# A change to a kernel

A Trainium2 kernel in raw Bass. Each change is traced through the code before it is run; then its result is given, and at the end why.

## The inputs

From the reference program:

~~~python
D_MODEL = 1024
BATCH = 1
SEQ = 256
DEPTH = 1
HEAD_DIM = 64
MIX_WIDTH = D_MODEL
A_WIDTH = MIX_WIDTH // 2
B_WIDTH = MIX_WIDTH - A_WIDTH
A_HEADS = A_WIDTH // HEAD_DIM
B_HEADS = B_WIDTH // (2 * HEAD_DIM)
DIL_PATTERNS = ((128, 1), (512, 4), (2048, 16))
BAND_BLOCK = 128
Q_BLOCK = 128
N_EXPERTS = 32
TOP_K = 4
D_FF = D_MODEL
SWIGLU_LIMIT = 7.0
SWIGLU_ALPHA = 1.702
MOE_BLOCK = 128
RMS_EPS = 1e-6
ATTN_SCALE = HEAD_DIM ** -0.5
IN_SIZES = (A_WIDTH, A_WIDTH, A_WIDTH, B_WIDTH, B_WIDTH, B_WIDTH)
IN_WIDTH = sum(IN_SIZES)
IN_SPLITS = tuple(int(v) for v in np.cumsum(IN_SIZES)[:-1])
DEPTH_2 = 2
GRID_W = 64
CTX_LEN = 256
N_Q_HEADS = 8
N_KV_HEADS = 2
GQA_GROUP = N_Q_HEADS // N_KV_HEADS
HEAD_DIM_2 = 128
ATTN_WIDTH = N_Q_HEADS * HEAD_DIM_2
KV_WIDTH = N_KV_HEADS * HEAD_DIM_2
ROPE_THETA = 10000.0
ROPE_FREQS = HEAD_DIM_2 // 4
ATTN_SCALE_2 = 1.0 / math.sqrt(HEAD_DIM_2)
GMLP_WIDTH = D_MODEL
GMLP_GROUPS = 4
GMLP_GROUP_DIM = GMLP_WIDTH // GMLP_GROUPS
def setup_inputs(seed=0):
    out = dict(first_inputs(seed))
    for name, value in second_inputs(seed + 1).items():
        if name != "x":
            out[name + "_2"] = value
    return out
def setup_inputs(seed=0):
    import zlib
    import numpy as np
    out = dict(_drawn_inputs(seed))
    spreads = {}
    factors = {'norm1_g': 2.817,
     'a_q_norm_g': 8.0,
     'a_k_norm_g': 8.0,
     'b_q_norm_g': 5.135,
     'b_k_norm_g': 4.755,
     'lambda_q1': 8.0,
     'lambda_q2': 2.914,
     'diff_norm_g': 4.555,
     'b_router': 4.59,
     'b_gate_up': 8.0,
     'b_down': 8.0,
     'ctx_2': 3.116,
     'q_norm_g_2': 8.0,
     'k_norm_g_2': 8.0,
     'conv_b_2': 7.909,
     'conv_norm_b_2': 8.0}
    for name, (base, spread) in spreads.items():
        noise = np.random.default_rng([zlib.crc32(name.encode()), seed]).standard_normal(out[name].shape)
        drawn = base * np.exp(spread * noise) if base else spread * noise
        out[name] = jnp.asarray(drawn.astype(out[name].dtype))
    for name, factor in factors.items():
        out[name] = (out[name] * factor).astype(out[name].dtype)
    return out
~~~

## The kernel

This version passes the check below. Parts that the changes do not touch are left out, as marked.

~~~python
from contextlib import ExitStack, contextmanager
import numpy as np
import concourse.bass as bass
from concourse import mybir
F32 = mybir.dt.float32
I32 = mybir.dt.int32
U32 = mybir.dt.uint32
ALU = mybir.AluOpType
ACT = mybir.ActivationFunctionType
AX = mybir.AxisListType.X
P = 128
D = 1024
KD = D // P
SEQ = 256
# ... lines 15 to 17 left out
NE, TOPK = 32, 4
# ... lines 19 to 25 left out
CPE = 12
# ... lines 27 to 32 left out
TAPS = 31
PADT = TAPS // 2
SEGW = SEQ + 2 * PADT
# ... lines 36 to 49 left out
HEAVY = ([("cg", k) for k in range(KD)] + [("qkv", i) for i in range(6)] + [("gu", i) for i in range(4)]
# ... lines 51 to 56 left out
def _place():
# ... lines 58 to 60 left out
    after = {("cg", 0): [("h", 3)], ("gu", 0): [("turn", 5)], ("qkv", 4): [("turn", 0)], ("qkv", 5): [("turn", 2)],
# ... lines 62 to 79 left out
        w = PLACES[w]
        now = 10 * e + MOMENT[w]
        ready = lambda s: all(done.get(d, now) <= now - (14 if s == ("mu",) else 2) for d in after.get(s, []))
        if w in "AB":
            slots = 2 * (NBLK - START) - 1
            quota = -(-(2 * (e - START) + (w == "B")) * len(HEAVY) // (slots + 2))
            if heavy and ready(heavy[0]) and len(HEAVY) - len(heavy) < quota:
                place[e, w] = heavy.pop(0)
                done[place[e, w]] = now
        else:
            for s in light:
                if ready(s):
                    light.remove(s)
                    place[e, w] = s
                    done[s] = now
                    break
    assert not heavy and not light, (heavy, light)
    return place
# ... lines 98 to 103 stand in the diff
    def put(name, n, dram=None):
        nonlocal c, d
        CH[name] = c
        c += n
        if dram is None:
            DRAM[name] = d
            d += n
        else:
            DRAM[name] = dram
    put("w_in", 12)
    put("pair", 2 * PAIRG)
    put("w_out", 4)
    put("pair2", 2 * PAIRL)
    CH["moe"] = c
    DRAM["moe"] = d
    d += NE * CPE
    CX = d
    d += len(HEAVY)
    for e in range(NBLK):
        for ci in range(CPE):
# ... lines 124 to 130 stand in the diff
                put(("cx", PLACE[e, w]), 1, CX + HEAVY.index(PLACE[e, w]))
    CH["after_moe"] = c
    DRAM["after_moe"] = d
    for l in range(LAYERS):
        put(("cg", l), 8)
        put(("gu", l), 4)
        put(("gv", l), 4)
        for br in ("gmlp", "attn", "conv"):
            if br == "attn":
                put(("qkv", l), 6)
            for n in range(2):
                put(("gate", br, l, n), 2)
                put(("out", br, l, n), 2)
        put(("w_out", l), 4)
        for h in range(2):
            put(("ff1", l, h), 8)
            put(("ff2", l, h), 8)
    CH["total"] = c
    DRAM["total"] = d
_plan()
COL = {}
def _cols():
    c = 0
    def put(name, n):
        nonlocal c
        COL[name] = c
        c += n
    put("cond", 24)
    put("b_ada", 48)
    put("norm1", 8)
    put("norm2", 8)
    put("qk_a", 2)
    put("qk_b", 2)
    put("diff", 1)
    for l in range(LAYERS):
        for n, w in (("ada_b", 48), ("mix_pre", 8), ("mix_post", 8), ("gmlp_norm", 8), ("conv_b", 8),
                     ("conv_g", 8), ("conv_nb", 8), ("ffn_pre", 8), ("ffn_post", 8), ("conv_w", TAPS * 8)):
            put((n, l), w)
# ... lines 169 to 172 left out
def _cst():
    c = 0
    for name, n in (("ident", 128), ("ones", 128), ("tri", 128), ("iota", 2 * CAP), ("iotae", NE), ("index", 1), ("lane", 1), ("fold", 32), ("pairsel", 2), ("cos", 128),
# ... lines 176 to 182 left out
class Signals:
    def __init__(self, nc, ctx, known, per):
        self.nc, self.ctx, self.known, self.per = nc, ctx, known, per
        self.sems, self.count, self.marks, self.newper = {}, {}, {}, {}
        self.tag, self.i, self.prefix, self.asked = None, None, "", -1
    def sem(self, name):
        if name not in self.sems:
            self.sems[name] = self.ctx.enter_context(self.nc.semaphore(name))
        return self.sems[name]
    def mark(self, name, *keys, inc=1):
        name = self.prefix + name
        self.count[name] = self.count.get(name, 0) + inc
        for key in keys:
            assert (self.prefix, key) not in self.marks, key
            self.marks[self.prefix, key] = (name, self.count[name], self.tag)
        return self.sem(name), inc
    def at(self, key, lag=0):
        found = self.known.get((self.prefix, key)) or self.known.get(("", key))
        if found is None:
            assert not self.known, key
            return self.sem("unknown"), 1
        name, v, tag = found
        step, trips = self.per.get((tag, name), (0, 1))
        if tag is not None and tag == self.tag:
            v -= lag * step
            assert v >= 1, (key, v)
            return self.sem(name), self.i * step + v
        return self.sem(name), v + step * (trips - 1)
    def last(self, name):
        name = self.prefix + name
        if self.tag is None:
            return self.sem(name), self.count[name]
        return self.sem(name), self.i * self.per.get((self.tag, name), (1, 1))[0] + self.count[name]
    @contextmanager
    def loop(self, eng, tag, trips):
        start = dict(self.count)
        self.tag = self.prefix + tag
# ... lines 220 to 228 left out
def build(nc, args, known, per):
    stream, mods_d, mods2_d, cols_d, rows_d, cst_d, x_d, ctx_d, ws_d, wr_d, bd_d, bgu_d, out_d = args
    with ExitStack() as ctx:
        def sb(name, shape, dt=F32):
            return ctx.enter_context(nc.sbuf_tensor(name, shape, dt))
# ... lines 234 to 238 left out
        x = sb("x", [P, TT, D])
        mod = sb("mod", [P, 48])
        modb = sb("modb", [P, 2, 48])
        aff = sb("aff", [P, 8, KD])
        cond = sb("cond", [P, 24])
        stats = sb("stats", [P, NSTAT])
        area = sb("area", [P, AREA])
        flag = sb("flag", [P, 2], I32)
        idx = sb("idx", [P, TT + 1, 8], U32)
        row_at = sb("row_at", [P, TT * TOPK], U32)
        slot_at = sb("slot_at", [P, 2], U32)
        ps = ctx.enter_context(nc.psum_tensor("ps", [P, 8, 512], F32))
        rows_h = nc.dram_tensor("input_rows", (2 * SEQ, 512), F32).ap()
        rows_y = nc.dram_tensor("expert_rows", (STORED * CAP, D), F32).ap()
        K = Signals(nc, ctx, known, per)
        mark, at, last = K.mark, K.at, K.last
        landed = [K.sem(f"weights_landed{s}") for s in range(RING)]
        inputs_stored = K.sem("input_rows_stored")
        inputs_came = [K.sem(f"input_rows_came{s}") for s in range(2)]
# ... lines 258 to 263 stand in the diff
        def v(off, *shape):
            n = int(np.prod(shape))
            assert off + n <= AREA, (off, n)
            ap = area[:, off:off + n]
            if len(shape) == 2:
                ap = ap.rearrange("p (a b) -> p a b", a=shape[0])
            if len(shape) == 3:
                ap = ap.rearrange("p (a b c) -> p a b c", a=shape[0], b=shape[1])
            return ap
        stat_at = {}
        stat_n = [0]
        def stat(key, n=1):
            if isinstance(key, tuple) and key[-1] in ("ms", "rt", "rstd"):
                key = key[:-1] + ("ssq",)
            if key not in stat_at:
                stat_at[key] = stat_n[0]
                stat_n[0] += n
                assert stat_n[0] <= NSTAT, stat_n
            return stats[:, stat_at[key]:stat_at[key] + n]
# ... lines 283 to 287 left out
        B1 = 2048
# ... lines 289 to 321 left out
        pick = v(B1 + 13269, TT, NE)
        gpick = v(B1 + 13333, TT, NE)
        eqb = v(B1 + 13397, TT, NE)
        gateT = v(B1 + 13461, SEQ)
        counts = v(B1 + 13717, NE)
        most = v(B1 + 13749, 8)
        came = [v(at_, D) for at_ in (25088, 26112, 18880, 19904)]
        gate2h = v(20928, 512)
        at_row = v(22704, TT, TOPK, NE)
        at_slot = v(22960, TT, TOPK)
        kept = v(22968, TT, TOPK)
        dgy = v(B1 + 2048, KD, P)
        gate2b = v(B1 + 3072, D)
        wr = v(23808, KD, NE)
        bdn = v(24064, D)
        mods = v(25088, 2, KD * MODW)
        def sums_at(e):
            return [m // MODG for m, at_ in enumerate(MOD_AT) if at_ is not None and at_ in ((e - 1, 1), (e, 0)) and m % MODG == MODG - 1]
# ... lines 340 to 350 stand in the diff
        def landing(m):
            n = m - LATE if m < HALF else m - HALF
            return (middle_landed if m < HALF else later_landed)[m % 2], 16 * (1 + n // 2)
        part2l = con("distB", 2 * MODC * P).rearrange("p (s n) -> p s n", s=2)
        part2lt = con("distB", MODC * P, 2 * MODC * P)
        hTc = v(B1 + 2048, KD, SEQ)
        gvc = v(B1 + 13760, TT, D)
        mergedc = v(B1 + 13760, KD, SEQ)
        glpc = v(18880, KD, SEGW)
        prc = v(21680, 512)
        ptc = v(22192, TT, SEQ)
        rsc = v(21680, SEQ)
        uTc = v(27136, KD, SEQ)
        tqc = v(27136, 4, 512)
        yc = v(27136, TT, D)
        qTc = v(29184, KD, SEQ)
        xnc = v(29184, TT, D)
        dgc = v(29184, KD, P)
# ... lines 369 to 372 left out
        def cvp(m):
            return v(21168 if m == 0 else 18880 + 2 * SEGW * (m - 1), 2, SEQ)
# ... lines 375 to 381 left out
        glp = v(10240, KD, 2, SEGW)
# ... lines 383 to 398 left out
        spill_landed = [K.sem(f"spill_weights_landed{s}") for s in range(RING)]
# ... lines 400 to 410 left out
        def _(pe):
# ... lines 412 to 429 left out
            def chunk(c):
                if c > K.asked:
                    pe.wait_ge(landed[c % RING], 16 * (c // RING + 1))
                    K.asked = c
                return ring[:, c % RING]
            def closed(ins, key, c, last_of_chunk, last_of_group):
                if last_of_chunk:
                    ins.then_inc(*mark("weights_used", ("chunk", c), *([("full", key)] if last_of_group else [])))
                elif last_of_group:
                    ins.then_inc(*mark("product_full", ("full", key)))
            def features(first, kgs, rhs, n, key, j0=0, nb=4, ready=None):
                for j in range(nb):
                    b = claim("acc", (key, j0 + j))
                    for k in range(4 * kgs):
                        if ready and j == 0:
                            pe.wait_ge(*at(ready[k]))
                        w = chunk(first + k // 4)
# ... lines 447 to 449 left out
            def tokens(first, kgs, lhs, tiles, key, ready=None, then=None):
                for t in range(tiles):
                    b = claim("acc", (key, t))
                    for k in range(4 * kgs):
                        if ready and t == 0:
                            pe.wait_ge(*at(ready[k]))
                        w = chunk(first + k // 4)
# ... lines 457 to 460 left out
            def close_sums(key, chunks, b):
                for m, g in enumerate(chunks):
# ... lines 463 to 482 left out
            for g in range(3):
                tokens(CH["w_in"] + 2 * g, 2, lambda k, t: hT1[:, k, t * P:(t + 1) * P], TT, ("proj", g),
# ... lines 485 to 487 left out
            def later_products():
                for g in range(3, 6):
                    for t in range(TT):
                        key = (("proj", g), t)
                        b = claim("side", key)
                        for k in range(KD):
                            c = CH["w_in"] + 2 * g + k // 4
                            w = chunk(c)
# ... lines 496 to 499 left out
            def pair_products():
                for n in range(PAIRG + PAIRL):
                    b = claim("side", ("pair", n))
                    pe.wait_ge(*at("condb"))
                    for k in range(KD):
                        c = (CH["pair"] + 2 * n if n < PAIRG else CH["pair2"] + 2 * (n - PAIRG)) + k // 4
                        w = chunk(c)
# ... lines 507 to 516 left out
            def fold_pair(n):
# ... lines 518 to 523 left out
                for j in range(4):
                    i = mm(ps[:, b, c0 + 2 * j:c0 + 2 * j + 2], pairb[n][:, j * P:(j + 1) * P], con("pairsel", 2), start=True, stop=True)
# ... lines 526 to 572 left out
            for k in range(KD):
                turn(lambda t: o1[:, t, k * P:(k + 1) * P], ("oT", k), TT, ["oA" if k < 4 else "oB"])
            for g in range(2):
                features(CH["w_out"] + 2 * g, 2, lambda k: hT1[:, k, :], SEQ, "mix", 4 * g,
                         ready=None if g else [("drained", ("oT", k)) for k in range(KD)])
# ... lines 578 to 626 left out
            def context_heavy(step, second):
# ... lines 628 to 630 left out
                if step == ("cg", 0):
# ... lines 632 to 636 left out
                n = CH["cx", step]
                w = chunk(n).rearrange("p a (b n) -> p (a b) n", n=SEQ)
# ... lines 639 to 648 left out
                ins.then_inc(*mark("weights_used", ("chunk", n), ("full", key)))
# ... lines 650 to 692 left out
                if kind in ("mu", "var"):
                    pe.wait_ge(*at(("C", "cv") if kind == "mu" else ("C", "cvsq")))
                    for k in range(KD):
                        ins = mm(ps[:, b, 0:SEQ], ones, cvc(k) if kind == "mu" else uTc[:, k, :], start=(k == 0), stop=(k == KD - 1))
                    ins.then_inc(*mark("mixed_full", ("full", key)))
                if kind == "bc":
                    pe.wait_ge(*at(("C", "dg")))
                    for j in range(4):
                        ins = mm(quarter(j), ones, dgc[:, 4 * i + j], start=True, stop=True)
                    ins.then_inc(*mark("spread_full", ("full", key)))
            def context_at(e):
                def work(place):
                    step = PLACE.get((e, place))
                    if place == "A" and e < TT:
                        totals_begin(e)
                    if step and place in "AB":
                        context_heavy(step, place == "B" and e < STORED)
                    elif step:
# ... lines 711 to 716 stand in the diff
                    base = 16 * (2 * NE * (K.spill_pass) + ci // RING + 1)
                    pe.wait_ge(spill_landed[ci % RING], K.i * 32 + base)
                return ring[:, ci % RING]
            def half(h):
                return slice(CAP * h, CAP * h + CAP)
            def project(tag, e, name, bank, first):
                for k in range(KD):
                    w = expert_chunk(e, first + k // 2, k % 2 == 0)
                    for h in range(2):
                        i = mm(ps[half(h), bank, :], xT[:, k % 4, half(k // 4)], w[:, 2 * (k % 2) + h, :],
                               start=False, stop=(k == KD - 1))
                    if k % 2:
                        i.then_inc(*mark("weights_used", (tag, "chunk", first + k // 2), *([(tag, name)] if k == KD - 1 else [])))
            def biases(tag, before):
                pe.wait_ge(*before("row"))
                for n in range(4):
                    r = slice(NE * n, NE * n + NE)
                    i = mm(ps[half(n % 2), (GATE, UP)[n // 2], :], pickrow[r, :], bgu[r, :], start=True, stop=False)
# ... lines 735 to 761 left out
            def expert(tag, e, before, scattered, weighed, upcoming, sums, work):
# ... lines 763 to 805 left out
                    if upcoming:
                        pe.wait_ge(*at((tag, "xT")))
                    for g in sums_at(e):
                        pe.wait_ge(*at(("folded", g)))
                        for r in range(4):
                            i = mm(ps[32 * r:32 * r + 32, TURN, 0:2 * MODG * MODC], con("fold", 32),
                                   folded[:, g % 2, r].rearrange("p f s -> p (f s)"), start=True, stop=True)
                    i.then_inc(*mark("modulation_full", (tag, "sums")))
                pe.wait_ge(*at((tag, "act")))
                for c in range(4):
                    i = nc.tensor.transpose(ps[:, GATE, c * P:(c + 1) * P], actb[:, c * P:(c + 1) * P], ident)
                i.then_inc(*mark("hidden_turned", (tag, "aTr")))
                work("B")
                work("l2")
                pe.wait_ge(*at((tag, "actT")))
                for k in range(KD):
                    w = expert_chunk(e, 8 + k // 2, k % 2 == 0)
                    for h in range(2):
# ... lines 824 to 830 stand in the diff
                    pe.wait_ge(*at((done, "y")))
                    pe.wait_ge(*at((done, "y+", 1) if t == 0 else (("end", tag), "y+", 0)))
                    scatter(("end", tag), t)
            def idle(place):
                pass
            pe.wait_ge(*at("bgu"))
            first = ("first", "moe")
            pe.wait_ge(*at((first, "sel")))
            gather(first)
            for n in range(PAIRG + 2, PAIRG + PAIRL):
                fold_pair(n)
            turn_rows(first)
            pe.wait_ge(*at(("drained", ("pairs", PAIRG))))
            for e in range(NBLK):
                prev = ("moe", e - 1) if e else first
                expert(("moe", e), e, lambda key: at((prev, key)), e > STORED, e >= STORED, e < NE, True, context_at(e))
            ending("moe", ("moe", NE))
            for e in range(NBLK, NBLK + 8):
# ... lines 849 to 852 left out
            with nc.tensor.If(over > 0):
                K.prefix = "spill_"
                for p in range(1, NPASS):
                    tag = f"moe{p}"
                    K.spill_pass = p - 1
                    pe.wait_ge(*at((("end", f"moe{p - 1}" if p > 1 else "moe"), "y+", 1)))
# ... lines 859 to 862 left out
                    with K.loop(pe, tag, NE):
                        expert(tag, None, lambda key: at((tag, key), lag=1), True, True, True, False, idle)
                    ending(tag, tag)
                pe.wait_ge(*at((("end", f"moe{NPASS - 1}"), "y+", 1)))
                K.prefix = ""
            for b in (0, 1, 2, 3, 6, 7):
                users.pop(b, None)
            for l in range(LAYERS):
# ... lines 871 to 882 left out
                for g in range(4):
                    features(CH["cg", l] + 2 * g, 2, hx, N, (L, "cg"), 4 * g,
# ... lines 885 to 887 left out
                for g in range(2):
                    features(CH["gu", l] + 2 * g, 2, hx, N, (L, "gu"), 4 * g)
                for g in range(2):
                    tokens(CH["gv", l] + 2 * g, 2, lambda k, t: hT[:, k, t * P:(t + 1) * P], nt, (L, "gv", g))
# ... lines 892 to 900 left out
                def branch(br, src, ready, between=None, after_gate=None):
                    for g in range(2):
                        if g and between:
                            between()
                        features(CH["gate", br, l, g], 2, hx, N, (L, "gate", br), 4 * g)
                        if g == 0 and after_gate:
                            after_gate()
                        features(CH["out", br, l, g], 2, lambda k: src[:, k, 0:N], N, (L, "out", br), 4 * g,
                                 ready=None if g else ready)
                branch("gmlp", uT, [(L, "usv", f) for f in range(KD)], after_gate=spatial)
                for g in range(3):
                    tokens(CH["qkv", l] + 2 * g, 2, lambda k, t: hT[:, k, t * P:(t + 1) * P],
# ... lines 913 to 929 left out
                def turn_probs(h, seg):
                    nk = 4 if seg == 0 else 2
                    key = (L, h, seg)
                    par = units.index((h, seg)) % 2
                    for t in range(TT):
                        turn(lambda j: tmp[:, 2 * par + t, j * P:(j + 1) * P], (key, "pt", t), nk, [(key, "p", t)])
                def average(h, seg):
# ... lines 937 to 939 left out
                    par = units.index((h, seg)) % 2
# ... lines 941 to 986 left out
                def parts(c, key, halves, between):
                    bs = [claim("acc", (key, j)) for j in range(4)]
                    for n, (lo, hi) in enumerate(halves):
                        between(n)
                        for j in range(4):
                            for k in range(KD):
                                if j == 0:
                                    pe.wait_ge(*at(("drained", ((L, "h2", n), k))))
                                w = chunk(c + k // 4)
# ... lines 996 to 999 left out
                def mixed(t, g):
                    b = claim("acc", ((L, "wo", g), t))
                    for k in range(KD):
                        if t == 0 and g == 0:
                            pe.wait_ge(*at((L, "merged", k)))
                        c = CH["w_out", l] + 2 * g + k // 4
                        i = mm(ps[:, b, :], merged[:, k, t * P:(t + 1) * P], chunk(c)[:, k % 4, :], start=(k == 0), stop=(k == KD - 1))
# ... lines 1007 to 1012 left out
                if l == 0:
                    parts(CH["ff1", l, 0], (L, "ff1", 0), ((SEQ, 2 * SEQ), (0, SEQ)),
                          lambda n: turned_rows((L, "h2", 1), (L, "xn2"), 0, TT) if n else None)
                    later_sums(MODS // MODG - 1, 1)
                else:
                    parts(CH["ff1", l, 0], (L, "ff1", 0), ((0, P), (P, SEQ)),
                          lambda n: turned_rows((L, "h2", n), (L, "xn2"), n, n + 1))
                for hf in range(2):
                    for g in range(4):
                        if g or hf:
                            features(CH["ff1", l, hf] + 2 * g, 2, hf_, nf * P, (L, "ff1", hf), 4 * g)
# ... lines 1024 to 1027 left out
                    for g in range(2):
# ... lines 1029 to 1033 left out
                        tokens(CH["ff2", l, hf] + 4 * g, 4, lambda k, t: hid[:, k, t * P:(t + 1) * P], nf, (L, "ff2", hf, g),
# ... lines 1035 to 1037 left out
        def _(dve):
# ... lines 1039 to 1132 left out
                V.tensor_copy(condb[:, :, 32 * s:32 * s + 32], cond[:, 8 + 8 * s:16 + 8 * s].unsqueeze(2).to_broadcast([P, KD, 32])).then_inc(*mark("vector_steps", *(["condb"] if s else [])))
# ... lines 1134 to 1190 left out
                V.tensor_copy(ov, ps[:, B(key), 0:256].rearrange("p (t d) -> p t d", t=TT)).then_inc(*mark("vector_steps", ("drained", key)))
# ... lines 1192 to 1233 left out
            for k in range(KD):
                dve.wait_ge(*at(("full", ("oT", k))))
                g = col("diff") if k >= 4 else 1.0
                TS(hT1[:, k, :], ps[:, B(("oT", k)), 0:SEQ], g, None, ALU.mult).then_inc(*mark("turned_read", ("drained", ("oT", k))))
# ... lines 1238 to 1259 left out
                V.tensor_copy(idxf[:, t, :], idx[:, t, :]).then_inc(*mark("vector_steps"))
# ... lines 1261 to 1290 left out
                V.tensor_copy(gate[:, 0:NE, t], gpick[:, t, :]).then_inc(*mark("vector_steps"))
# ... lines 1292 to 1297 left out
            def busiest():
# ... lines 1299 to 1302 left out
                V.tensor_copy(flag[:, 1:2], idx[:, TT, 0:1]).then_inc(*mark("vector_steps"))
                V.tensor_copy(stat("top"), idx[:, TT, 0:1]).then_inc(*mark("vector_steps"))
# ... lines 1305 to 1308 left out
                TS(onehot[:, NE:NBLK], con("index", 1), stat("top"), None, ALU.is_equal).then_inc(*mark("vector_steps"))
                TS(eqb[:, 0, :], con("iotae", NE), stat("top"), None, ALU.is_equal).then_inc(*mark("vector_steps"))
# ... lines 1311 to 1316 left out
                    V.tensor_reduce(table[:, NE, :], pick, AX, ALU.add).then_inc(*mark("vector_steps"))
# ... lines 1318 to 1341 left out
            def modulation_parts(at_):
                if at_ in MOD_AT:
                    m = MOD_AT.index(at_)
# ... lines 1345 to 1377 left out
            def context_taps():
                w = lambda k, tap: col(("conv_w", 0), tap * 8 + k)
                for m in range(KD // 2):
                    for tap in range(TAPS):
                        for k in (2 * m, 2 * m + 1):
                            src = glpc[:, k, tap:tap + SEQ]
# ... lines 1384 to 1393 left out
            after_cg = [at_ for at_, step in PLACE.items() if step == ("cg", KD - 1)][0][0]
            def context_fill(e, n):
                if e > after_cg:
                    for _ in range(n):
                        if next(ctaps, 0) == 0:
                            return
            def pairs(a):
                return a.rearrange("p (a q) -> p a q", a=2)
            def context_heavy(step):
                kind, i = step[0], step[-1]
                key = ("C",) + step
                if kind in ("gate", "wo") or step == ("qkv", 1):
                    if step == ("wo", 3):
                        r = rstd_of(("C", "y"), TT, D)
                        dve.wait_ge(*at(("drained", ("C", "bc", 1))))
                        for t in range(TT):
                            STT(yc[:, t, :], yc[:, t, :], r[:, t:t + 1], bcc, ALU.mult, ALU.mult).then_inc(*mark("vector_steps"))
                            dve.wait_ge(*last("vector_steps"))
                            TT_(ctxr[:, t, :], ctxr[:, t, :], yc[:, t, :], ALU.add).then_inc(*mark("x_updated", ("L0", "x1", TT + t)))
# ... lines 1413 to 1418 stand in the diff
                    if i == KD - 1:
                        dve.wait_ge(*last("products_taken"))
                if kind in ("gu", "gv"):
                    if step == ("gu", 0):
                        dve.wait_ge(*at(("full", ("C", "turn", 5))))
                    dve.wait_ge(*at(("sq", key)))
                    TS(tbc, tbc, 0.044715, 1.0, ALU.mult, ALU.add).then_inc(*mark("vector_steps"))
                    dve.wait_ge(*last("vector_steps"))
                    TT_(tbc, tbc, ps[:, b, :], ALU.mult).then_inc(*mark("cubics_ready", ("cub", key)))
                    dve.wait_ge(*at(("gs", key)))
                    dst = uTc[:, 2 * i:2 * i + 2, :] if kind == "gu" else gvc[:, :, SEQ * i:SEQ * i + SEQ]
                    TT_(dst, pairs(tbc), pairs(ps[:, b, :]), ALU.mult).then_inc(*mark("products_taken", ("drained", key)))
                    if step == ("gv", 3):
                        dve.wait_ge(*at(("C", "gvq")))
                        V.tensor_reduce(stat((("C", "gv"), "ssq"), TT), stat(("C", "gvq"), 8).rearrange("p (t i) -> p t i", t=TT), AX, ALU.add).then_inc(*mark("vector_steps", ("ssq", ("C", "gv"))))
                        r = rstd_of(("C", "gv"), TT, D)
                        for t in range(TT):
                            j = TS(gvc[:, t, :], gvc[:, t, :], r[:, t:t + 1], None, ALU.mult)
# ... lines 1437 to 1456 left out
                        dve.wait_ge(*last("vector_steps"))
                        TT_(dst, dst, pairs(tbc), ALU.add).then_inc(*mark("products_taken", ("drained", key), *([("C", "merged")] if step == ("out", "conv", 3) else [])))
                    dve.wait_ge(*last("products_taken"))
                    if step == ("out", "attn", 3):
                        TT_(modb[:, 1, 16:24], mod2[:, 0, 1, 16:24], col(("ada_b", 0), 16, 8), ALU.add).then_inc(*mark("vector_steps"))
                        dve.wait_ge(*last("vector_steps"))
                        TT_(aff[:, 5], modb[:, 1, 16:24], col(("mix_post", 0), 0, 8), ALU.mult).then_inc(*mark("vector_steps"))
                        dve.wait_ge(*last("vector_steps"))
                        for k in range(KD):
                            j = TS(dgc[:, k], ident, aff[:, 5, k:k + 1], None, ALU.mult)
                        j.then_inc(*mark("diagonals", ("C", "dg")))
            def context_light(step):
                kind, i = step[0], step[-1]
                key = ("C",) + step
                if kind in ("turn", "prob", "avg", "bc"):
                    return
                if step == ("h", 0):
                    dve.wait_ge(*last("modulation_read"))
# ... lines 1475 to 1482 stand in the diff
                dve.wait_ge(*at(("full", key)))
                b = B(key)
                if kind == "h":
                    for j in range(2):
                        k = 2 * i + j
                        n = TS(hTc[:, k, :], ps[:, b, j * SEQ:(j + 1) * SEQ], aff[:, 1, k:k + 1], modb[:, 1, k:k + 1], ALU.mult, ALU.add)
                    n.then_inc(*mark("modulated", ("drained", key)))
                if kind == "score":
                    V.tensor_reduce(stat(("C", "nm"), TT), pairs(ps[:, b, :]), AX, ALU.max, negate=True).then_inc(*mark("maxima_ready", ("C", "nm", i)))
                    dve.wait_ge(*at(("drained", key)))
                    V.reciprocal(stat(("C", "rd"), TT), stat(("C", "den"), TT)).then_inc(*mark("vector_steps"))
                    dve.wait_ge(*last("vector_steps"))
                    TT_(pairs(prc), pairs(prc), stat(("C", "rd"), TT).unsqueeze(2).to_broadcast([P, TT, SEQ]), ALU.mult).then_inc(*mark("probs_ready", ("C", "p", i)))
                if kind == "sv":
                    for j in range(2):
                        f = 2 * i + j
                        bs = rows[:, ROW["bs"] + P * i:ROW["bs"] + P * i + P].unsqueeze(1).to_broadcast([P, TT, P])
                        STT(pairs(smc), pairs(ps[:, b, j * SEQ:(j + 1) * SEQ]), col(("gmlp_norm", 0), f), bs, ALU.mult, ALU.add).then_inc(
# ... lines 1501 to 1539 left out
                V.tensor_reduce(at_slot, at_row, AX, ALU.add).then_inc(*mark("vector_steps"))
# ... lines 1541 to 1563 left out
            def expert(tag, e, before, scattered, weighed, upcoming, main, work):
# ... lines 1565 to 1620 left out
                if not upcoming:
# ... lines 1622 to 1625 left out
                    dve.wait_ge(*at((tag, "chunk", CPE - 1)))
# ... lines 1627 to 1641 left out
            first = ("first", "moe")
            choose(first, 0)
            V.tensor_reduce(onehot[:, 0:NE], ident.rearrange("p (r e) -> p e r", e=NE), AX, ALU.add).then_inc(*mark("vector_steps"))
# ... lines 1645 to 1651 left out
            for e in range(NBLK):
                prev = ("moe", e - 1) if e else first
                expert(("moe", e), e, lambda key: at((prev, key)), e > STORED, e >= STORED, e < NE, True, context_at(e))
            for t in range(TT):
                tag = ("end", "moe")
# ... lines 1657 to 1663 left out
            with nc.vector.If(over > 0):
                K.prefix = "spill_"
                V.memset(yacc, 0.0).then_inc(*mark("vector_steps"))
                dve.wait_ge(*last("vector_steps"))
                for p in range(1, NPASS):
                    tag = f"moe{p}"
# ... lines 1670 to 1674 left out
                    dve.wait_ge(*at((("moe", NBLK - 1), "bias")) if p == 1 else last("row_picked"))
                    V.tensor_copy(pickrow, onehot[:, 0:1].to_broadcast([P, CAP])).then_inc(*mark("row_picked", (("first", tag), "row")))
                    dve.wait_ge(*at((("first", tag), "rows")))
                    with K.loop(dve, tag, NE) as e:
# ... lines 1679 to 1684 left out
                K.prefix = ""
# ... lines 1686 to 1712 left out
            for l in range(LAYERS):
# ... lines 1714 to 1724 left out
                V.memset(glp[:, :, :, 0:PADT], 0.0).then_inc(*mark("vector_steps"))
                dve.wait_ge(*last("vector_steps"))
                V.memset(glp[:, :, :, SEQ + PADT:SEGW], 0.0).then_inc(*mark("vector_steps"))
# ... lines 1728 to 1739 left out
                for k in range(KD):
                    ka, kb = ((L, "cg"), 2 * k), ((L, "cg"), 2 * k + 1)
                    dve.wait_ge(*at(("full", ka)))
                    dve.wait_ge(*at(("drained", kb)))
                    TT_(glp[:, k, 0:ns, PADT:PADT + SEQ], segs(ps[:, B(ka), 0:N]), segs(tmp[:, k % 4, 0:N]), ALU.mult).then_inc(*mark("products_taken", ("drained", ka)))
# ... lines 1745 to 2000 left out
        def _(act):
# ... lines 2002 to 2008 left out
            def sumsq(key, tiles, junk, ready=()):
                for r in ready:
                    act.wait_ge(*at(r))
                for t, src in enumerate(tiles):
# ... lines 2013 to 2059 left out
            for h in range(B_HEADS):
# ... lines 2061 to 2073 left out
                A(pairb[h], ps[:, B(("pair", h)), :], ACT.Identity).then_inc(*mark("products_copied", ("drained", ("pair", h))))
# ... lines 2075 to 2079 left out
            def pair_sums(n):
                act.wait_ge(*at(("full", ("pair", n))))
                act.wait_ge(*at(("full", ("pairs", n - 2)) if n > PAIRG + 1 else ("part", MOD1 - 1)))
                A(pairb[n], ps[:, B(("pair", n)), :], ACT.Identity).then_inc(*mark("products_copied", ("drained", ("pair", n))))
# ... lines 2084 to 2108 left out
            def context_heavy(step):
# ... lines 2110 to 2115 left out
                earlier = [p for p in HEAVY[:HEAVY.index(step)] if p[0] not in ("gate", "wo") and p != ("qkv", 1)]
                if earlier and kind != "wo" and step != ("qkv", 1):
                    act.wait_ge(*at(("drained", ("C",) + earlier[-1])))
                if kind == "cg":
# ... lines 2120 to 2200 left out
            def expert(tag, weighed, upcoming, store, work):
# ... lines 2202 to 2222 left out
                act.wait_ge(*at((tag, "chunk", CPE - 1)))
# ... lines 2224 to 2232 left out
            rows_in(("first", "moe"))
            context_squares()
            for e in range(NBLK):
                expert(("moe", e), e >= STORED, e < NE, (e,), context_at(e))
            act.wait_ge(*at("flag"))
            over = nc.scalar.value_load(flag[0:1, 0:1], min_val=0, max_val=1)
            with nc.scalar.If(over > 0):
                K.prefix = "spill_"
                for p in range(1, NPASS):
                    tag = f"moe{p}"
                    A(stat(("primer", tag)), stat(("x1", "rt"), TT)[:, 0:1], ACT.Identity).then_inc(*mark("outputs_ready"))
                    rows_in(("first", tag))
                    with K.loop(act, tag, NE):
                        expert(tag, True, True, None, idle)
                K.prefix = ""
            for l in range(LAYERS):
# ... lines 2249 to 2262 left out
                for k in range(KD):
                    kb = ((L, "cg"), 2 * k + 1)
                    act.wait_ge(*at(("full", kb)))
                    if k >= 4:
                        act.wait_ge(*at(("drained", ((L, "cg"), 2 * k - 8))))
# ... lines 2268 to 2275 left out
                for n in range(len(items) + 1):
                    if n < len(items):
                        key, dst, w_ = items[n]
                        act.wait_ge(*at(("full", key)))
                        act.wait_ge(*at(("drained", items[n - 4][0]) if n >= 4 else ("drained", ((L, "cg"), 8 + 2 * n))))
# ... lines 2281 to 2370 left out
                        act.wait_ge(*at(("full", key)))
                        if j >= 8:
                            act.wait_ge(*at((L, "hid", hf, j - 8)))
                        elif hf:
                            act.wait_ge(*at((L, "hid", 0, j + 8)))
                        A(tmp[:, j % 8, 0:NF], ps[:, B(key), 0:NF], ACT.Relu).then_inc(*mark("relus_ready", ("drained", key)))
                    if hf == 0:
                        spread(1)
                        for g in range(2):
                            for t in range(nf):
                                key = ((L, "ff2", 0, g), t)
                                act.wait_ge(*at(("full", key)))
                                A(yb[:, t, 512 * g:512 * g + 512], ps[:, B(key), :], ACT.Identity).then_inc(*mark("products_copied", ("drained", key)))
                for t in range(nf):
                    sumsq(((L, "y", 1), t), [yb[:, t, :]], junkb, [("drained", ((L, "ff2", 1, 1), t))])
                    if l + 1 < LAYERS:
                        sumsq(((f"L{l + 1}", "n1"), t), rowsx[t:t + 1], junkb, [(L, "x2", t)])
        @block.gpsimd
# ... lines 2389 to 2394 stand in the diff
                if n < NBLK:
                    pool.wait_ge(*at(("found", n)))
                    pool.wait_ge(*at((("moe", n - 3) if n > 2 else ("first", "moe"), "xTr")))
                    nc.gpsimd.indirect_dma_start(xes[n % 2], None, rows_h, bass.IndirectOffsetOnAxis(ap=slot_at[:, n % 2:n % 2 + 1], axis=0)).then_inc(inputs_came[n % 2], 16)
            pool.wait_ge(*at("row_at"))
            pool.wait_ge(rows_stored, 32 * STORED)
            for n in range(TT * TOPK):
                if n >= 4:
                    pool.wait_ge(*at(("taken", n - 4)))
                t, j = n % TT, n // TT
                nc.gpsimd.indirect_dma_start(came[n % 4], None, rows_y, bass.IndirectOffsetOnAxis(ap=row_at[:, TOPK * t + j:TOPK * t + j + 1], axis=0)).then_inc(rows_came[n % 4], 16)
            pool.wait_ge(*at(("L0", "xn", 0)))
            for l in range(LAYERS):
                N = SEQ
                L = f"L{l}"
                def load_sums(m):
                    if m > LATE + 1:
                        pool.wait_ge(*at(("part2", m - 2)))
# ... lines 2413 to 2415 left out
                for br in ("attn", "conv"):
                    for f in range(KD):
# ... lines 2418 to 2421 left out
                        if l == 0 and (br, f) in (("attn", 0), ("conv", 3), ("conv", 4)):
                            load_sums(HALF + 1 + (("attn", 0), ("conv", 3), ("conv", 4)).index((br, f)))
        @block.sync
        def _(sp):
            used = K.sem("weights_used")
            def load(c, slot_, sem):
                sp.dma_start(ring[:, slot_], stream[c].rearrange("p (k n) -> p k n", k=4)).then_inc(sem, 16)
            def one(c, d):
                if c >= RING:
                    sp.wait_ge(used, c - RING + 1)
                load(d, c % RING, landed[c % RING])
# ... lines 2433 to 2435 left out
                sp.dma_start(mods[:, g % 2], mods_d[g]).then_inc(mods_landed[g % 2], 16)
            end, cut = CH["total"], CH["after_moe"]
            for g in range(EARLY):
                load_mod(g)
            for c in range(CH["moe"]):
                one(c, c)
                for g in {6: (6, 7), 7: (8,), 8: (9, 10), 9: (11,), 10: (12,), 11: (13,), 12: (14,), 13: (15,)}.get(c, ()):
                    load_mod(g)
            sp.wait_ge(*at(("part", MOD1 - 1)))
            def context(e, place):
                step = PLACE.get((e, place))
                if step and place in "AB":
                    one(CH["cx", step], DRAM["cx", step])
            for e in range(NBLK):
                if e == NE:
                    sp.wait_ge(*at("flag"))
                    top = nc.sync.value_load(flag[0:1, 1:2], min_val=0, max_val=NE - 1)
                for ci in range(CPE):
# ... lines 2454 to 2460 stand in the diff
            over = nc.sync.value_load(flag[0:1, 0:1], min_val=0, max_val=1)
            with nc.sync.If(over > 0):
                sp.wait_ge(used, CH["after_moe"])
                again = K.sem("spill_weights_used")
                for ci in range(CPE):
                    if ci >= RING:
                        sp.wait_ge(again, ci - RING + 1)
                    load(DRAM["moe"] + ci, ci % RING, spill_landed[ci % RING])
                for p in range(NPASS - 1):
                    with sp.Fori(0 if p else 1, NE) as e:
                        for ci in range(CPE):
                            sp.wait_ge(again, e * CPE + (CPE * NE * p + ci - RING + 1))
                            load(e * CPE + (DRAM["moe"] + ci), ci % RING, spill_landed[ci % RING])
                sp.wait_ge(again, CPE * NE * (NPASS - 1))
            shift = DRAM["after_moe"] - cut
            nxt_c = cut
            while nxt_c % RING:
                one(nxt_c, nxt_c + shift)
# ... lines 2479 to 2484 left out
            for c in range(full_ * RING, end):
                one(c, c + shift)
# ... lines 2487 to 2491 left out
            sp.wait_ge(K.sem("stored"), 16 * TT)
    return K
def _constants():
# ... lines 2495 to 2501 left out
    c[:, CST["index"]] = p % NE
# ... lines 2503 to 2517 left out
        at = P * t
# ... lines 2519 to 2525 left out
def kernel(**inputs):
# ... lines 2527 to 2529 left out
    stream = np.empty((DRAM["total"], P, 2048), np.float32)
    def put(name, w):
        c = _chunks(w)
        at = DRAM[name]
        stream[at:at + len(c)] = c
# ... lines 2535 to 2538 left out
    put("w_in", a["w_in"][0])
    put("pair", a["ada_w_2"][0][:, 0:512 * PAIRG])
    put("w_out", a["w_out"][0])
    put("pair2", a["ada_w_2"][0][:, 512 * PAIRG:512 * (PAIRG + PAIRL)])
    for e in range(NE):
        at = DRAM["moe"] + CPE * e
        gu = a["w_gate_up"][0, e]
        for n, w in enumerate((gu[:, 0:D], gu[:, D:2 * D], a["w_down"][0, e])):
            stream[at + 4 * n:at + 4 * n + 4] = w.reshape(4, 2, P, D).transpose(0, 2, 1, 3).reshape(4, P, 2048)
    for l in range(LAYERS):
        w = a["w_in_2"][l]
        cg = w[:, 3584:5632].reshape(D, 2, KD, P).transpose(0, 2, 1, 3).reshape(D, 2 * D)
        put(("cg", l), cg)
        put(("gu", l), w[:, 1536:2560])
        put(("gv", l), w[:, 2560:3584])
        put(("qkv", l), w[:, 0:1536])
        for br, off, out in (("attn", 0, "w_attn_o_2"), ("gmlp", 1024, "w_gmlp_o_2"), ("conv", 2048, "w_conv_o_2")):
            for n in range(2):
                put(("gate", br, l, n), w[:, 5632 + off + 512 * n:5632 + off + 512 * n + 512])
                put(("out", br, l, n), a[out][l][:, 512 * n:512 * n + 512])
        put(("w_out", l), a["w_out_2"][l])
        for h in range(2):
            put(("ff1", l, h), a["w_ff1_2"][l][:, 2048 * h:2048 * h + 2048])
            put(("ff2", l, h), a["w_ff2_2"][l][2048 * h:2048 * h + 2048])
    w = a["w_in_2"][0]
    out_of = {"attn": (0, a["w_attn_o_2"][0]), "gmlp": (1024, a["w_gmlp_o_2"][0]), "conv": (2048, a["w_conv_o_2"][0])}
    for step in HEAVY:
        kind, i = step[0], step[-1]
        if kind == "cg":
# ... lines 2568 to 2576 left out
        stream[DRAM["cx", step]] = part.reshape(KD, P, SEQ).transpose(1, 0, 2).reshape(P, 2048)
# ... lines 2578 to 2598 left out
    arrays = {
        "stream": stream,
# ... lines 2601 to 2612 left out
    def program(known, per):
        nc = bacc.Bacc("TRN2", target_bir_lowering=False, num_devices=1)
        args = [nc.dram_tensor(n, w.shape, F32, kind="ExternalInput").ap() for n, w in arrays.items()]
        args.append(nc.dram_tensor("out", (P, TT, D), F32, kind="ExternalOutput").ap())
# ... lines 2617 to 2621 left out
~~~

## The check

Each version is built for the chip and then run in the instruction-level simulator with its race detector on. The run must end, and the outputs must be finite and agree with the reference within bounds. A version can fail by a data race, a semaphore race, a deadlock, NaN or inf, wrong values, a read of memory that it has not written, or a refusal by the build. The simulator fills memory that was never written with NaN and refuses most reads of bytes that still belong to an earlier tile.

## Change 1, to the kernel above

~~~diff
--- before.py
+++ after.py
@@ -98,6 +98,7 @@
 PLACE = _place()
 CH = {}
 DRAM = {}
+SPARE = [(0, ci) for ci in range(8, 12)]
 def _plan():
     c = 0
     d = 0
@@ -124,7 +125,8 @@
             for w in "AB" if ci == 8 else "":
                 if (e, w) in PLACE:
                     put(("cx", PLACE[e, w]), 1, CX + HEAVY.index(PLACE[e, w]))
-            put(("moe", e, ci), 1, DRAM["moe"] + (e * CPE if e < NE else 0) + ci)
+            if (e, ci) not in SPARE:
+                put(("moe", e, ci), 1, DRAM["moe"] + (e * CPE if e < NE else 0) + ci)
     for e in range(NBLK, NBLK + 8):
         for w in "AB":
             if (e, w) in PLACE:
@@ -258,6 +260,7 @@
         rows_stored = K.sem("expert_rows_stored")
         rows_came = [K.sem(f"expert_rows_came{s}") for s in range(4)]
         shared_landed = K.sem("shared_modulation_landed")
+        spare_landed = [K.sem(f"spare_weights_landed{s}") for s in range(len(SPARE))]
         later_landed = [K.sem(f"later_modulation_landed{s}") for s in range(2)]
         middle_landed = [K.sem(f"middle_modulation_landed{s}") for s in range(2)]
         mods_landed = [K.sem(f"modulation_weights_landed{s}") for s in range(2)]
@@ -340,11 +343,12 @@
         def part1(g):
             return v(B1 + 14336 if g == EARLY - 1 else MODW * (g % EARLY if g < EARLY else g - EARLY), MODW)
         condb = v(B1 + 4096, KD, 64)
-        pairb = [v(B1 + 4608, 512), v(B1 + 7168, 512)] * 2 + [v(27136, 512), v(27648, 512)] * 2
+        pairb = [v(B1 + 4608, 512), v(B1 + 7168, 512)] * 2 + [v(29184, 512), v(29696, 512)] * 2
         part2 = v(B1 + 15808, MODC, MODC * P)
         part2t = v(B1 + 16320, 2 * MODC * P)
         folded = rows[:, 0:256].rearrange("p (g r f s) -> p g r f s", g=2, r=4, f=MODG * MODC)
         mods2 = v(25088, KD, MODC * P)
+        spare = [v(at_, 4, 512) for at_ in (25088, 27136, 15808, 18880)]
         modsl = [v(8192, KD, MODC * P), v(23008, KD, MODC * P)]
         modsm = [modsl[0], v(20960, KD, MODC * P)]
         HALF = LATE + MODG // 2
@@ -711,6 +715,10 @@
                         context_light(step)
                 return work
             def expert_chunk(e, ci, wait_it):
+                if not K.prefix and (e, ci) in SPARE:
+                    n = SPARE.index((e, ci))
+                    pe.wait_ge(spare_landed[n], 16)
+                    return spare[n]
                 if not K.prefix:
                     return chunk(CH["moe", e, ci])
                 if wait_it:
@@ -824,7 +832,7 @@
                         i = mm(ps[half(h), APART if apart else DOWN, :], actT[:, k % 4, half(k // 4)], w[:, 2 * (k % 2) + h, :],
                                start=(k == 0), stop=(k == KD - 1))
                     if k % 2:
-                        i.then_inc(*mark("weights_used", (tag, "chunk", 8 + k // 2)))
+                        i.then_inc(*mark("spare_used" if (e, 8 + k // 2) in SPARE else "weights_used", (tag, "chunk", 8 + k // 2)))
                 work("l3")
             def ending(tag, done):
                 for t in range(TT):
@@ -1413,6 +1421,10 @@
                     return
                 dve.wait_ge(*at(("full", key)))
                 b = B(key)
+                if step == ("cg", 0):
+                    dve.wait_ge(*at((("moe", 0), "chunk", CPE - 1)))
+                    V.memset(glpc[:, :, 0:PADT], 0.0).then_inc(*mark("vector_steps"))
+                    V.memset(glpc[:, :, SEQ + PADT:SEGW], 0.0).then_inc(*mark("vector_steps"))
                 if kind == "cg":
                     dve.wait_ge(*at(("C", "sig", i)))
                     TT_(glpc[:, i, PADT:PADT + SEQ], ps[:, b, 0:SEQ], tbc[:, 0:SEQ], ALU.mult).then_inc(*mark("products_taken", ("drained", key)))
@@ -1475,8 +1487,6 @@
                     TT_(modb[:, 1, 0:16], mod2[:, 0, 1, 0:16], col(("ada_b", 0), 0, 16), ALU.add).then_inc(*mark("vector_steps"))
                     dve.wait_ge(*last("vector_steps"))
                     STT(aff[:, 1], modb[:, 1, 8:16], 1.0, col(("mix_pre", 0), 0, 8), ALU.add, ALU.mult).then_inc(*mark("vector_steps"))
-                    V.memset(glpc[:, :, 0:PADT], 0.0).then_inc(*mark("vector_steps"))
-                    V.memset(glpc[:, :, SEQ + PADT:SEGW], 0.0).then_inc(*mark("vector_steps"))
                     dve.wait_ge(*last("vector_steps"))
                 if kind == "mu":
                     context_fill(NBLK, 1000)
@@ -2389,6 +2399,10 @@
         def _(pool):
             pool.wait_ge(*at("x1"))
             pool.wait_ge(*at(("part", MOD1 - 1)))
+            for n, (e, ci) in enumerate(SPARE):
+                if n == 2:
+                    pool.wait_ge(*at(("full", ("oT", KD - 1))))
+                pool.dma_start(spare[n], stream[DRAM["moe"] + CPE * e + ci].rearrange("p (k n) -> p k n", k=4)).then_inc(spare_landed[n], 16)
             pool.wait_ge(inputs_stored, 64)
             for e in range(NBLK):
                 n = e + 2
@@ -2454,7 +2468,8 @@
                     if ci == 8:
                         context(e, "A")
                         context(e, "B")
-                    one(CH["moe", e, ci], DRAM["moe", e, ci] if e < NE else top * CPE + (DRAM["moe"] + ci))
+                    if (e, ci) not in SPARE:
+                        one(CH["moe", e, ci], DRAM["moe", e, ci] if e < NE else top * CPE + (DRAM["moe"] + ci))
             for e in range(NBLK, NBLK + 8):
                 for place in "AB":
                     context(e, place)
~~~

### Trace

**1. The hunks.**
- `SPARE` = (0,8), (0,9), (0,10), (0,11), the four down-projection chunks of expert 0.
- `_plan` gives those four no `CH` entry.
- Four semaphores `spare_weights_landed0..3`.
- `pairb[4..7]` moves from area columns 27136/27648 to 29184/29696. `spare[n]` is 2048 columns at 25088, 27136, 15808, 18880.
- `expert_chunk` returns `spare[n]` after a wait. The down product marks `spare_used` instead of `weights_used`.
- The `glpc` edge memsets move from step `("h", 0)` to heavy step `("cg", 0)`, behind a wait.
- The Pool queue issues four DMAs into `spare`.
- The sync queue skips those four in its ring loads.

**2. Do the ring counts still agree?** With `CH["moe"]` = c, chunks (0,0..7) take c to c+7. Then come any `cx` chunks of expert 0, then (1,0) and so on. The sync queue walks e=0 with ci 0..7, calls `context(e,"A")` and `context(e,"B")` at ci=8, then skips 8..11, which is the same order. A middle trip (e=5) skips nothing. The last block, e=32, uses `top * CPE + (DRAM["moe"] + ci)` as before. The producer waits `used >= c - RING + 1`, and `weights_used` rises once per chunk that has a `CH` number, because the four others count on `spare_used`. `sp.wait_ge(used, CH["after_moe"])` also stays exact, both sides falling by four. `landed[c % RING]` with `16 * (c // RING + 1)` runs over a contiguous c. `K.asked` only grows. The counts close.

**3. DRAM addresses.** The removed `put` passed an explicit `dram`, so `d` does not move. `CX` and `DRAM["after_moe"]` are unchanged, and `shift = DRAM["after_moe"] - cut` absorbs the smaller `cut`. The tail's `while nxt_c % RING` realigns to any starting residue; the repeating part after it is left out. The Pool source `stream[DRAM["moe"] + CPE * e + ci]` is `DRAM["moe"] + 8..11` with the same rearrangement as `load`. The host fills offsets 8..11 from `w_down`. The values are right.

**4. The spill pass.** There `K.prefix` is set, so `expert_chunk` bypasses `spare`. `expert(tag, None, ...)` tests `(None, 8 + k//2) in SPARE`, which is false, so the mark is `spill_weights_used`. The spill loads restart at ci=0 with their own semaphores, waiting first for all main chunks. This closes.

**5. Semaphore values.** Each `spare_landed[n]` gets one DMA's 16, and the PE waits for 16. The Trainium skill (DMA page) says that only the full 16 means all data landed, and that one semaphore should serve one in-flight buffer; both hold. The key `(("moe",0),"chunk",11)` now resolves to `spare_used` at 4. That sits on the ninth to twelfth down pairs' closing matmul, and the PE completes matmuls in order, so ACT's wait on this key still means the product is complete.

**6. Extents.** 25088+2048 = 27136, +2048 = 29184; `pairb` then occupies 29184..30208, inside the passing `qTc`, which ends at 31232. 15808+2048 = 17856, the start of `part2` (B1+15808). 18880+2048 = 20928, the start of `gate2h`. `part2t` (18368, 2·MODC·P) ends at 18880 with MODC=2. The router scratch ends at B1+13749+8 = 15805, below 15808. None of the four overlaps another or these neighbours.

**7. Old tenants of the spare ranges.** `mods` starts at 25088 and is read until `("part", MOD1 - 1)`, which Pool awaits before the DMAs. `part1(EARLY - 1)` starts at 16384 inside `spare[2]`; Pool's waits on `x1`, that part and `("full", ("oT", 7))` come first. The attention buffers in lines 289 to 321 are left out. The wait for oT covers PE reads of `o1`; what else lies there is not visible.

**8. Later tenants.** `tqc`, `uTc`, `yc`, `gvc` and `glpc` belong to heavy context steps or what follows them. Any such step run in block 1 or later starts with PE products issued after expert 0's down products, so a wait on its `full` key implies that the spare reads are over. `came` is gathered only after `rows_stored` reaches `32 * STORED`. `mods2` (25088, 2048 columns) coincides exactly with `spare[0]`. Is a `mods2` load issued before expert 0's chunk 8 is read? Neither the sync nor the Pool code printed loads it; the table `MOD_AT` is left out. This stays unproved, not a shown fault.

**9. Moved `pairb`.** Writer: ACT in `pair_sums`, after `("part", MOD1 - 1)` for n=4,5 and after `("full", ("pairs", n - 2))` for 6,7; with two alternating buffers both rules are the same as before. Reader: PE `fold_pair`, finished before `turn_rows(first)`. The first new overlap is with `xnc` at 29184. ACT runs `rows_in(("first","moe"))`, which takes the turned rows, before `context_squares()`; statistics for `xnc` therefore follow the PE's folds. Its writer is left out, but this dependence orders it if it uses those statistics.

**10. Moved memsets.** `glpc` covers 18880..21168, over `spare[3]`. In the old place, at `("h", 0)`, zeros could hit landed weights; now DVE waits for `(("moe",0),"chunk",11)` first. Is the wait circular? `("cg",0)` requires `("h",3)`, and a heavy step needs `len(HEAVY) - len(heavy) < quota`, where quota is at most 0 for e below START and for place A at START. Placing it in block 0 would need START=0 and four light steps already finished. START's value is left out, but nothing printed puts cg 0 there; from block 1 on, the PE has already issued chunk 11 and no cycle exists.

**11. Are the zero edges visible to their readers?** The two memsets touch columns 0..14 and 271..285, and the following `TT_` writes 15..270, all disjoint. The tap reads begin only when `e > after_cg`, after cg 7. DVE meets `last("vector_steps")` waits in between, for instance in block work. The remaining wait in `("h", 0)` still covers the `STT` into `aff[:, 1]`. The early return before the memset cannot take `("cg",0)`, since its condition names `gate`, `wo` and `("qkv", 1)`.

**12. Pool queue.** The spare DMAs precede `inputs_stored` and need only `x1`, the part and oT, none of which depends on expert 0. The DMAs are plain, same-dtype copies, legal from GpSimd. No cycle.

**13. Weighing.** Counts, addresses, spill path and the moved memsets close. The riskiest access is the `spare[0]` write under `mods2`, whose use is not visible, followed by attention buffers below `spare[2..3]`. For the visible tenant, `pool.wait_ge(*at(("part", MOD1 - 1)))` closes the range, and the `glpc` overlap is closed by the wait on chunk `CPE - 1`. The forecast is a pass; a data race is the main alternative.

Verdict before the run: it passes the check (chance of passing: 68 in 100).

### Result

The version passed the check. It also gave the right result on a Trainium2 chip.

## Why change 1 passed

A near version failed with a semaphore race:

~~~text
SemaphoreRace: PE (I-1030) waits for semaphore $115 spare_weights_landed >= 16, which can be met by Pool (I-18009) (incremented it to 16) and also by Pool (I-18013) (incremented it to 64): on hardware the wait may pass after either.
~~~

From that version to this one:

~~~diff
--- before.py
+++ after.py
@@ -261,5 +261,5 @@
         rows_came = [K.sem(f"expert_rows_came{s}") for s in range(4)]
         shared_landed = K.sem("shared_modulation_landed")
-        spare_landed = K.sem("spare_weights_landed")
+        spare_landed = [K.sem(f"spare_weights_landed{s}") for s in range(len(SPARE))]
         later_landed = [K.sem(f"later_modulation_landed{s}") for s in range(2)]
         middle_landed = [K.sem(f"middle_modulation_landed{s}") for s in range(2)]
@@ -718,5 +718,5 @@
                 if not K.prefix and (e, ci) in SPARE:
                     n = SPARE.index((e, ci))
-                    pe.wait_ge(spare_landed, 16 * (n + 1))
+                    pe.wait_ge(spare_landed[n], 16)
                     return spare[n]
                 if not K.prefix:
@@ -2403,5 +2403,5 @@
                 if n == 2:
                     pool.wait_ge(*at(("full", ("oT", KD - 1))))
-                pool.dma_start(spare[n], stream[DRAM["moe"] + CPE * e + ci].rearrange("p (k n) -> p k n", k=4)).then_inc(spare_landed, 16)
+                pool.dma_start(spare[n], stream[DRAM["moe"] + CPE * e + ci].rearrange("p (k n) -> p k n", k=4)).then_inc(spare_landed[n], 16)
             pool.wait_ge(inputs_stored, 64)
             for e in range(NBLK):
~~~

The easiest break is the hand-off from four Pool DMAs in flight together to the PE. Pool issues them with no wait on a previous one's completion; only `if n == 2` waits, and that is for `("full", ("oT", KD - 1))`, a PE product. The passing version gives each DMA its own `spare_landed[n]`, incremented once by 16, and `pe.wait_ge(spare_landed[n], 16)` can be met only when that buffer has fully landed.

The near version differs only there: one `spare_weights_landed`, and waits for `16 * (n + 1)`. Its message says that the first wait, `>= 16`, can be met by Pool I-18009 (to 16) and also by I-18013 (to 64). Likely these are the first and the last spare DMA; the message does not name the buffers. The deciding rule is in the Trainium skill's DMA page and agrees with the message: two DMAs in flight on one semaphore can fill each other's count, so one semaphore per in-flight slot. The near version on a chip: not run.

The other risk is reuse of the memory. The moved `glpc` memsets touch `spare[3]` at 18880, and `dve.wait_ge(*at((("moe", 0), "chunk", CPE - 1)))` holds them until the PE has read it.

The trace in hindsight. The forecast was right. Step 5 decided it: one DMA, one semaphore, a wait for the full 16, exactly what the near version lacks. One phrase there is false: "the ninth to twelfth down pairs' closing matmul". The down product has four pairs, and key `"chunk"` 11 sits on the fourth alone (k = 7), where `spare_used` reaches 4. Step 7 rested on left-out attention buffers, step 8 on `MOD_AT`, step 9 on the unprinted `xnc` writer, step 10 on `START`. The simulator's pass settles that its race detector found no conflict there; the chip's right result is one observation, and proves no order.

To carry over. When a change adds several DMAs in flight at once, check that each buffer has its own semaphore and that the wait asks for the full 16, or that every increment a wait on a shared semaphore does not count is ordered after that wait or after the increments it counts; without that order, a shared count below the total does not say which DMA landed.
